# A change to a kernel

A Trainium2 kernel in Tile. Each change is traced through the code before it is run; then its result is given, and at the end why.

## The inputs

From the reference program:

~~~python
D_MODEL = 2048
BATCH = 1
SEQ = 256
DEPTH = 2
MEM_LEN = 256
EPS = 1e-6
ROPE_THETA = 10000.0
POOL_WINDOWS = (2, 4, 8, 16)
POOL_GROUPS = len(POOL_WINDOWS)
POOL_GC = D_MODEL // POOL_GROUPS
N_HEADS = 16
HEAD_DIM = D_MODEL // N_HEADS
IDX_HEADS = 16
IDX_DIM = 64
TOPK_MAX = 256
Q_BLOCK = 128
X_HEADS = 4
X_HEAD_DIM = 128
FFN_HIDDEN = ((8 * D_MODEL + 3 * 256 - 1) // (3 * 256)) * 256
ATTN_SPLITS = (N_HEADS * HEAD_DIM, HEAD_DIM, HEAD_DIM, IDX_HEADS * IDX_DIM, IDX_DIM, IDX_HEADS)
ATTN_IN = sum(ATTN_SPLITS)
N_POOL_LAYERS = (DEPTH + 1) // 2
N_ATTN_LAYERS = DEPTH // 2
HEAD_DIM_2 = 64
HALF_DIM = HEAD_DIM_2 // 2
N_MIXERS = 4
N_HEADS_PER_MIXER = 8
MIX_WIDTH = N_MIXERS * N_HEADS_PER_MIXER * HEAD_DIM_2
IN_COLS = 4 * MIX_WIDTH + N_HEADS_PER_MIXER
N_QK_NORMED = 3
RMS_EPS = 1e-6
DILATED_SEGMENTS = ((128, 1), (512, 4), (2048, 16))
MOBA_BLOCK = 256
MOBA_TOPK = 3
MOBA_Q_CHUNK = 64
NEG = -1e30
SCALE = HEAD_DIM_2 ** -0.5
_drawn_inputs = setup_inputs
def setup_inputs(seed=0):
    out = dict(first_inputs(seed))
    for name, value in second_inputs(seed + 1).items():
        if name != "x":
            out[name + "_2"] = value
    return out
def setup_inputs(seed=0):
    import zlib
    import numpy as np
    out = dict(_drawn_inputs(seed))
    spreads = {}
    factors = {'norm_xattn': 7.207,
     'norm_memory': 5.672,
     'norm_gain_2': 4.979,
     'q_norm_gain_2': 8.0,
     'k_norm_gain_2': 8.0}
    for name, (base, spread) in spreads.items():
        noise = np.random.default_rng([zlib.crc32(name.encode()), seed]).standard_normal(out[name].shape)
        drawn = base * np.exp(spread * noise) if base else spread * noise
        out[name] = jnp.asarray(drawn.astype(out[name].dtype))
    for name, factor in factors.items():
        out[name] = (out[name] * factor).astype(out[name].dtype)
    return out
~~~

## The kernel

This version passes the check below. Parts that the changes do not touch are left out, as marked.

~~~python
from contextlib import ExitStack
import numpy as np
import concourse.bacc as bacc
import concourse.bass as bass
import concourse.tile as tile
from concourse import mybir
from concourse.bass_utils import run_bass_kernel_spmd
F32 = mybir.dt.float32
F32R = mybir.dt.float32r
I32 = mybir.dt.int32
AF = mybir.ActivationFunctionType
OP = mybir.AluOpType
AX = mybir.AxisListType
S = 256
D = 2048
KC = 16
# ... lines 17 to 20 left out
RAW_BUFS, HL_BUFS = 4, 4
STAGES = ("pool", "x0", "f0", "dsa", "x1", "f1", "b0", "b1")
G_MIX, G_XA, G_FFN, G_MEM, G_FIN, G_2, G_PS = 0, 2, 4, 6, 7, 8, 10
C_ID, C_COLS, N_C1 = 0, 1, 2
C_CAUS, N_CD = 0, 3
# ... lines 26 to 28 left out
def _plan():
    p = []
    st = set(STAGES)
# ... lines 32 to 44 left out
    def ffn(i):
        h = 0
        for n in HB_PARTS:
            for j in range(h, h + n):
                p.append((("fg", i, j), 2048))
                p.append((("fu", i, j), 2048))
            for m in range(16):
                p.append((("fo", i, h, m), n * 128))
            h += n
    def dsa():
        p.append((("dki",), 1280))
        for j in range(8):
            p.append((("dqi", j), 2048))
        p.append((("dk",), 2048))
        p.append((("dv",), 2048))
        for j in range(16):
            p.append((("dq", j), 2048))
        for part in range(2):
            for j in range(8):
                p.append((("do", part, j), 2048))
    def blk(i):
        for j in range(16):
            p.append((("bg", i, j), 2048))
        p.append((("bf", i), 128))
        for m in (0, 2, 1, 3):
            for k in ("bq", "bk", "bv"):
                for j in range(4):
                    p.append(((k, i, m, j), 2048))
        for m in range(16):
            p.append((("bo", i, m), 12 * 128))
        for j in range(4):
            p.append((("bo2", i, j), 2048))
# ... lines 77 to 80 left out
    if "pool" in st:
        for g in range(4):
            p.append((("pw", g), 2048))
    if "x0" in st:
        xatt(0)
    if "f0" in st:
        ffn(0)
    if "dsa" in st:
        dsa()
    if "x1" in st:
        xatt(1)
    if "f1" in st:
        ffn(1)
    if "b0" in st:
        blk(0)
    if "b1" in st:
        blk(1)
    return p
class Net:
    def __init__(self, ctx, tc, A):
# ... lines 101 to 113 stand in the diff
            return A["w_" + k][key[1], key[2]]
        if k == "pw":
            return A["w_pw"][key[1]]
        if k == "fg":
            return A["w_fi"][key[1], key[2]]
        if k == "fu":
            return A["w_fi"][key[1], 44 + key[2]]
        if k == "fo":
            _, i, h, m = key
            n = dict(zip((0, 16, 32), HB_PARTS))[h]
            return A["w_fo"][i, m][:, h * 128:(h + n) * 128]
        if k in ("dki", "dk", "dv"):
            return A["w_" + k]
        if k in ("dqi", "dq"):
            return A["w_" + k][key[1]]
        if k == "do":
            return A["w_do"][key[1], key[2]]
        if k == "bg":
            return A["w_bg"][key[1], key[2]]
        if k == "bf":
            return A["w_bf"][key[1]]
        if k in ("bv", "bq", "bk"):
            return A["w_" + k][key[1], key[2], key[3]]
        if k == "bo":
            return A["w_bo"][key[1], key[2]]
        if k == "bo2":
            return A["w_bo2"][key[1], key[2]]
        raise KeyError(key)
    def _dma_to(self, n):
        while self.nd < min(n, len(self.plan)):
            key, o, f = self.plan[self.nd]
            t = self.wpool.tile([128, TF], F32, name="wraw", bufs=RAW_BUFS)
            self.nc.sync.dma_start(t[:, :f], self._wap(key)[:, o:o + f])
            self.raw[self.nd] = t
            self.nd += 1
# ... lines 149 to 170 stand in the diff
        return (*self.curt, o % tf)
    BUFS = {"t": 8, "fs2": 2, "P": 4, "PT": 3, "sq2": 4, "ny": 4, "rx": 4, "rot": 1, "QK": 3, "V2": 2}
    def tmp(self, tag="t", shape=(128, 256), dt=F32):
        pool = self.tpool if tag == "t" or shape[-1] <= 16 else self.ph
        return pool.tile(list(shape), dt, name=tag, tag=tag, bufs=self.BUFS.get(tag, 3))
    def hb(self, c, dt=F32R):
        return self.big.tile([128, 512], dt, name=f"hb{c}", tag=f"hb{c}", bufs=1)
    def ps(self, name):
        return self.psum.tile([128, 512], F32, name=name, tag=name, bufs={"mm": 3, "s": 2, "t": 2, "o": 1}[name])
    def ident(self, a=0, b=128):
        return self.cst[a:b, a:b]
    def tick(self):
        for g in list(self.gens):
            try:
                next(g)
            except StopIteration:
                self.gens.remove(g)
        if self.feed is not None:
            self.feed()
    def drain(self):
        while self.gens:
            self.tick()
# ... lines 193 to 198 stand in the diff
            hi, lo, o = self.w(key, off + i * 128)
            nc.tensor.matmul(ps, hi[:, o:o + 128], x, start=(i == 0), stop=False, skip_group_check=True)
            nc.tensor.matmul(ps[:, 256:512], lo[:, o:o + 128], x[:, 0:256], start=False,
# ... lines 202 to 207 stand in the diff
        for i, x in enumerate(xs):
            hi, lo, o = self.w(key, off + i * 128)
            p = ps[:, 0:256]
            nc.tensor.matmul(p, hi[:, o:o + 128], x[:, 0:256], start=(first and i == 0), stop=False)
            nc.tensor.matmul(p, hi[:, o:o + 128], x[:, 256:512], start=False, stop=False)
# ... lines 213 to 218 stand in the diff
            nc.tensor.matmul(ps[0:n, :], hi[:, o:o + n], x, start=(i == 0), stop=False, skip_group_check=True)
            nc.tensor.matmul(ps[0:n, 256:512], lo[:, o:o + n], x[:, 0:256], start=False,
# ... lines 221 to 226 stand in the diff
            wh, wl = hi[:, o:o + n], lo[:, o:o + n]
            for b in range(2):
                xh, xl = x[:, b * 128:b * 128 + 128], x[:, 256 + b * 128:256 + b * 128 + 128]
# ... lines 230 to 235 stand in the diff
        else:
            self.evq.append(fn)
            try:
                next(self.stat)
            except StopIteration:
                self.stat = None
# ... lines 242 to 244 left out
    def summed(self, ps, n=128):
        nc = self.nc
        b = self.tmp()
        nc.scalar.activation(b[0:n], ps[0:n, 256:512], AF.Copy)
        t = self.tmp()
        nc.vector.tensor_add(t[0:n], ps[0:n, 0:256], b[0:n])
        return t[0:n]
    def scaled(self, ps, R, out, n=128):
        self.nc.gpsimd.tensor_tensor(out, self.summed(ps, n), R[0:n], op=OP.mult)
    def unit(self, key, xs, fn):
# ... lines 255 to 269 stand in the diff
        if fast:
            nc.scalar.activation(q, src, AF.Square)
        else:
            nc.gpsimd.tensor_tensor(q, src, src, op=OP.mult)
        if not first:
            nc.gpsimd.tensor_tensor(acc, acc, q, op=OP.add)
    def rsqrt(self, y, v, n):
        nc = self.nc
        h = self.tmp("rsh", (128, n))
        i = self.tmp("rsi", (128, n), I32)
        t = self.tmp("rst", (128, n))
        nc.vector.tensor_scalar(h, v, -0.5, None, op0=OP.mult)
        nc.vector.tensor_scalar(i, v.bitcast(I32), 1, None, op0=OP.arith_shift_right)
        nc.vector.tensor_scalar(y.bitcast(I32), i, -1.0, float(0x5F3759DF), op0=OP.mult, op1=OP.add)
        for _ in range(4):
            nc.vector.tensor_mul(t, y, y)
            nc.vector.tensor_mul(t, t, h)
            nc.vector.scalar_tensor_tensor(y, t, 1.5, y, op0=OP.add, op1=OP.mult)
# ... lines 288 to 293 left out
    def bcast(self, out, r):
# ... lines 295 to 299 left out
        nc.scalar.activation(out, p[:, 0:256], AF.Copy)
    def norm_gen(self, acc, Rn, Rb):
        p = self.rowsum(acc)
        v = self.tmp("rsv", (128, 2))
        self.nc.vector.tensor_scalar(v, p, 1.0 / D, EPS, op0=OP.mult, op1=OP.add)
        self.rsqrt(Rn, v, 2)
        yield
        self.bcast(Rb, Rn)
    def norm2_gen(self, acc, acc2, Rn, Rb, X1b):
# ... lines 309 to 313 left out
        nc.vector.tensor_scalar(v, p, 1.0 / D, EPS, op0=OP.mult, op1=OP.add)
        self.rsqrt(r1, v, 2)
        p = self.rowsum(acc2)
# ... lines 317 to 319 left out
        nc.vector.tensor_scalar(v, v, 1.0, EPS, op0=OP.mult, op1=OP.add)
        self.rsqrt(r2, v, 2)
        nc.vector.tensor_mul(Rn, r1, r2)
        yield
        self.bcast(Rb, Rn)
        self.bcast(X1b, r1)
    def gain(self, n, c):
        return self.gains[:, n * 16 + c:n * 16 + c + 1]
    def prep(self, nxt, m, fast=False):
        if nxt is None:
            return
        x = self.XT[:, m, :]
        if nxt == "out":
            if m % 4 == 3:
# ... lines 334 to 352 stand in the diff
            self.stat = self.norm2_gen(self.acc, self.acc2, self.Rn, self.Rb, self.X1b)
        else:
            self.stat = self.norm_gen(self.acc, self.Rn, self.Rb)
    def resid(self, ps, m, nxt):
        nc = self.nc
# ... lines 358 to 360 left out
        self.prep(nxt, m)
    def resid_m(self, ps, m, nxt):
        x = self.XT[:, m, :]
        self.nc.vector.tensor_add(x, ps[:, 0:256], x)
        self.prep(nxt, m, True)
    QB = ((0, 128), (128, 384))
    def scores(self, fill, mask=None, maskr=None):
        nc = self.nc
        s = self.ps("s")
        P = self.tmp("P", (128, 384))
        fill(s)
        src = s
        if mask is not None:
            nc.vector.tensor_add(P, s[:, 0:384], mask)
            src = P
        nm = self.tmp("nm", (128, 2))
        sums = self.tmp("sums", (128, 2))
        for b, (lo, hi) in enumerate(self.QB):
            nc.vector.tensor_reduce(nm[:, b:b + 1], src[:, lo:hi], axis=AX.X, op=OP.max, negate=True)
            nc.scalar.activation(P[:, lo:hi], src[:, lo:hi], AF.Exp, bias=nm[:, b:b + 1], scale=1.0,
                                 accum_out=sums[:, b:b + 1])
        return P, sums
    def normed(self, ps):
        nc = self.nc
        P, sums = ps
        rec = self.tmp("rec", (128, 2))
        nc.vector.reciprocal(rec, sums)
        for b, (lo, hi) in enumerate(self.QB):
            nc.vector.tensor_scalar(P[:, lo:hi], P[:, lo:hi], rec[:, b:b + 1], None, op0=OP.mult)
        return P
    def turned(self, P):
        nc = self.nc
        pt = self.ps("t")
        for c in (0, 128, 256):
            nc.tensor.transpose(pt[:, c:c + 128], P[:, c:c + 128], self.ident())
        PT = self.tmp("PT", (128, 384))
        nc.scalar.activation(PT, pt[:, 0:384], AF.Copy)
        return PT
    def weighted(self, outs, Vs, PTs):
        nc = self.nc
        for o, V, PT in zip(outs, Vs, PTs):
            nc.tensor.matmul(o, V(0), PT[:, 0:256], start=True, stop=False, skip_group_check=True)
        for o, V, PT in zip(outs, Vs, PTs):
            nc.tensor.matmul(o[:, 128:256], V(1), PT[:, 256:384], start=False, stop=True, skip_group_check=True)
    def pair_gen(self, fills, Vs, outs, done, mask=None):
        a = self.scores(fills[0], mask)
        yield
        P0 = self.normed(a)
        a = self.scores(fills[1], mask)
        yield
        T0 = self.turned(P0)
        P1 = self.normed(a)
        yield
        T1 = self.turned(P1)
        yield
        o = outs()
        self.weighted(o, Vs, (T0, T1))
        done(o)
    def mem_prep(self, mload):
# ... lines 420 to 433 stand in the diff
        nc = self.nc
        KT = self.kvp[i].tile([128, 4, 256], F32, name=f"KT{i}")
        self.KT[i] = KT
        def ev(ps, j):
            nc.vector.scalar_tensor_tensor(KT[:, j, :], self.summed(ps), 128.0 ** -0.5, self.Mb, op0=OP.mult,
                                           op1=OP.mult)
        for j in range(4):
            self.unit(("xk", i, j), self.M, lambda ps, j=j: ev(ps, j))
    def kv_v(self, i, stat=None):
# ... lines 443 to 446 left out
        for j in range(4):
            self.mm_n(pp, ("xv", i, j), self.M[4 * j:4 * j + 4], 512, j == 0, j == 3)
            if stat is not None and j >= 2:
                next(stat, None)
            self.tick()
        for b in range(2):
            nc.vector.tensor_scalar(VN[:, b, :], pp[b], self.Mn[:, b:b + 1], None, op0=OP.mult)
    def pool_gen(self, pm):
# ... lines 455 to 462 stand in the diff
        yield
        for g in range(4):
            win = 2 << g
            for hf in range(2):
                c0 = 4 * g + 2 * hf
                h = cur = pm.tile([128, 2, 272], F32, name="pc", tag="pc", bufs=4)
                nc.vector.memset(cur[:, :, 0:16], 0.0)
                nc.gpsimd.tensor_tensor(cur[:, :, 16:272], self.XT[:, c0:c0 + 2, :],
                                        self.Rb[:, None, :].to_broadcast([128, 2, 256]), op=OP.mult)
# ... lines 472 to 476 left out
                while sh < win:
                    nx = pm.tile([128, 2, 272], F32, name="pc", tag="pc", bufs=4)
                    if 2 * sh < win:
                        nc.vector.memset(nx[:, :, 0:16], 0.0)
                    nc.vector.tensor_add(nx[:, :, 16:272], cur[:, :, 16:272], cur[:, :, 16 - sh:272 - sh])
                    cur = nx
                    sh *= 2
                d = pm.tile([128, 2, 256], F32, name="pd", tag="pd", bufs=1)
                nc.vector.tensor_mul(d, cur[:, :, 16:272], cnt[:, g:g + 1, :].to_broadcast([128, 2, 256]))
# ... lines 486 to 492 stand in the diff
            for c in range(4):
                m = 4 * g + c
                ps = self.mm_m(("pw", g), c * 512, self.X[4 * g:4 * g + 4])
                x = self.XT[:, m, :]
                self.nc.vector.scalar_tensor_tensor(x, ps[:, 0:256], self.gain(G_PS, m), x, op0=OP.mult,
                                                    op1=OP.add)
            for c in range(4):
                self.prep(nxt, 4 * g + c, True)
# ... lines 501 to 506 stand in the diff
                             start=True, stop=True)
        nm = self.tmp("nm", (128, 2))
        nc.vector.tensor_reduce(nm, s.rearrange("p (b k) -> p b k", b=2), axis=AX.X, op=OP.max, negate=True)
        P = self.tmp("P", (128, 512))
        sums = self.tmp("sums", (128, 2))
        for b in range(2):
            nc.scalar.activation(P[:, b * 256:b * 256 + 256], s[:, b * 256:b * 256 + 256], AF.Exp,
                                 bias=nm[:, b:b + 1], scale=1.0, accum_out=sums[:, b:b + 1])
        rec = self.tmp("rec", (128, 2))
        nc.vector.reciprocal(rec, sums)
        for b in range(2):
            nc.vector.tensor_scalar(P[:, b * 256:b * 256 + 256], P[:, b * 256:b * 256 + 256],
                                    rec[:, b:b + 1], None, op0=OP.mult)
        yield
        pt = self.ps("t")
        for b in range(2):
            for k in range(2):
                nc.tensor.transpose(pt[:, k * 256 + b * 128:k * 256 + b * 128 + 128],
                                    P[:, b * 256 + k * 128:b * 256 + k * 128 + 128], self.ident())
        PT = self.tmp("PT", (128, 512))
        nc.scalar.activation(PT, pt, AF.Copy)
        yield
        o = self.ps("o")[:, 0:256]
# ... lines 530 to 538 stand in the diff
            self.kv_k(i)
        self.O = [None] * 4
        self.softmax_tables()
# ... lines 542 to 555 stand in the diff
        h0 = 0
        for n in HB_PARTS:
            H = [None] * n
            for j in range(n):
                st = {}
                def ev_g(ps, st=st):
                    g = self.tmp()
                    nc.gpsimd.tensor_tensor(g, self.summed(ps), self.Rb, op=OP.mult)
                    sg = self.tmp()
                    nc.scalar.activation(sg, g, AF.Silu)
                    s2 = self.tmp("fs2")
                    nc.gpsimd.tensor_tensor(s2, sg, self.Rb, op=OP.mult)
                    st["s"] = s2
                def ev_u(ps, st=st, j=j, H=H):
                    h = self.tmp()
                    nc.vector.tensor_mul(h, self.summed(ps), st["s"])
                    H[j] = self.hb(j)
                    self.split(H[j], h)
# ... lines 574 to 587 stand in the diff
        parts, rest = [], two_pi
        for _ in range(3):
            q = 2.0 ** (7 - np.floor(np.log2(rest)))
            parts.append(float(np.floor(rest * q) / q))
            rest -= parts[-1]
        parts.append(float(np.float32(rest)))
        magic = 1.5 * 2 ** 23
        pi_below = float(np.nextafter(np.float32(np.pi), np.float32(0)))
        for name, col in (("a", 0), ("i", 1)):
            inv = self.cst[:, C_COLS * 128 + 2 * col:C_COLS * 128 + 2 * col + 1]
            sgn = self.cst[:, C_COLS * 128 + 2 * col + 1:C_COLS * 128 + 2 * col + 2]
            ang = self.tmp()
            nc.vector.tensor_scalar(ang, pf, inv, None, op0=OP.mult)
            k = self.tmp()
            nc.vector.tensor_scalar(k, ang, float(1.0 / two_pi), magic, op0=OP.mult, op1=OP.add)
# ... lines 603 to 610 stand in the diff
            nc.vector.tensor_scalar(sn, sn, sgn, None, op0=OP.mult)
            b = self.tmp()
            nc.vector.tensor_scalar(b, ang, -1.0, None, op0=OP.mult)
            nc.vector.tensor_tensor(b, b, ang, op=OP.min)
# ... lines 615 to 620 stand in the diff
            nc.sync.dma_start(rot[a:a + half], x[a + half:a + 2 * half])
            nc.sync.dma_start(rot[a + half:a + 2 * half], x[a:a + half])
        yield
        c = x.shape[1]
        cb, sb = (t[0:n, None, :].to_broadcast([n, c, 256]) for t in (cs, sn))
        nc.gpsimd.tensor_tensor(x, x, cb, op=OP.mult)
        nc.vector.tensor_tensor(rot, rot, sb, op=OP.mult)
        yield
        nc.vector.tensor_add(x, x, rot)
        if then:
            then()
    def dsa(self, nxt):
# ... lines 633 to 641 stand in the diff
        QI = dp.tile([128, 8, 256], F32, name="QI")
        WI = dp.tile([128, 2, 16], F32, name="WI")
        VT = dp.tile([128, 256], F32, name="VT")
        VA = dp.tile([128, 2, 128], F32, name="VA")
        MASK = dp.tile([128, 384], F32R, name="MASK")
        QA, O = [None] * 16, [None] * 16
        st = {"qi": 0}
        ready = []
        ps = self.mm_few(("dki",), 80)
        def ev_ki(ps):
            self.scaled(ps, self.Rb, KW[:, 0, :], 80)
# ... lines 653 to 655 left out
            def gen():
# ... lines 657 to 661 left out
                yield
                yield from self.rope_gen(KW[0:64, 0:1, :], KW[0:64, 1:2, :], 32, *self.ropes["i"], then, 64)
            self.gens.append(gen())
        self.after(lambda: ev_ki(ps))
        self.tick()
        def ev_qi(ps, j):
            self.scaled(ps, self.Rb, QI[:, j, :])
            if j % 4 == 3:
# ... lines 670 to 672 left out
                self.gens.append(self.rope_gen(QI[:, j - 3:j + 1, :], rot, 32, *self.ropes["i"], then))
        for j in range(8):
            self.unit(("dqi", j), self.X, lambda ps, j=j: ev_qi(ps, j))
            if j == 5:
                self.gens.append(self.index_gen(st, QI, KI, WI, MASK, cd))
        def ev_k(ps):
            self.scaled(ps, self.Rb, KA[:, 0, :])
            def then():
                nc.vector.tensor_scalar(KA[:, 0, :], KA[:, 0, :], 128.0 ** -0.5, None, op0=OP.mult)
            self.gens.append(self.rope_gen(KA[:, 0:1, :], KA[:, 1:2, :], 64, *self.ropes["a"], then))
        self.unit(("dk",), self.X, ev_k)
        def ev_v(ps):
            self.scaled(ps, self.Rb, VT)
            def gen():
# ... lines 687 to 691 left out
                yield
            self.gens.append(gen())
        self.unit(("dv",), self.X, ev_v)
        def heads_gen(h):
# ... lines 696 to 707 left out
            yield
            P = [self.normed(x) for x in a]
            yield
            T = [self.turned(x) for x in P]
            yield
# ... lines 713 to 715 left out
            for r in range(2):
                O[h + r] = self.hb(h + r)
                self.split(O[h + r], o[:, r * 256:r * 256 + 256])
        def feed():
            if st.get("mask") and ready and st["next"] + 1 in ready:
                self.gens.append(heads_gen(st["next"]))
# ... lines 722 to 724 left out
        def ev_q(ps, j):
            self.scaled(ps, self.Rb, QA[j][:, 0, :])
            self.gens.append(self.rope_gen(QA[j][:, 0:1, :], QA[j][:, 1:2, :], 64, *self.ropes["a"],
                                           lambda: ready.append(j)))
        for j in range(16):
            QA[j] = self.big.tile([128, 2, 256], F32, name=f"qa{j}", tag=f"hb{j}", bufs=1)
            self.unit(("dq", j), self.X, lambda ps, j=j: ev_q(ps, j))
            if j == 0:
                self.softmax_tables()
        while O[7] is None:
            self.tick()
        for part in range(2):
            if part:
# ... lines 738 to 743 stand in the diff
                    self.resid(ps, 2 * t + c, nxt if part else None)
                self.tick()
    def index_gen(self, st, QI, KI, WI, MASK, cd):
        nc = self.nc
        acc = self.ph.tile([128, 384], F32, name="iacc")
        nc.vector.tensor_copy(acc, cd)
        h = 0
        while h < 16:
            if st["qi"] * 8 <= h:
                yield
                continue
            rels = []
            for r in range(2):
# ... lines 757 to 761 left out
                rel = self.tmp("P", (128, 384))
                nc.scalar.activation(rel, s[:, 0:384], AF.Relu)
                rels.append(rel)
            yield
            for r in range(2):
                for b, (lo, hi) in enumerate(self.QB):
                    nc.vector.scalar_tensor_tensor(acc[:, lo:hi], rels[r][:, lo:hi], WI[:, b, h + r:h + r + 1],
                                                   acc[:, lo:hi], op0=OP.mult, op1=OP.add)
            h += 2
        for r in range(8):
            for b, (lo, hi) in enumerate(self.QB):
                m8 = self.tmp("m8", (128, 8))
                nc.vector.max(m8, acc[:, lo:hi])
                nc.vector.match_replace(acc[:, lo:hi], m8, acc[:, lo:hi], -3e38)
            if r % 3 == 2:
                yield
        nc.vector.tensor_scalar(acc, acc, -2e38, NEG, op0=OP.is_gt, op1=OP.mult)
        nc.vector.tensor_add(MASK, acc, cd)
        st["mask"] = True
    def hn_gen(self, x, gain, put):
# ... lines 782 to 784 left out
        yield
# ... lines 786 to 788 left out
        nc.scalar.activation(y, p, AF.Ln, scale=1.0 / 64, bias=self.eps)
        nc.scalar.activation(y, y, AF.Exp, scale=-0.5)
# ... lines 791 to 802 left out
        ps = self.mm_few(("bf", i), 8)
# ... lines 804 to 808 left out
        nc.scalar.activation(l, l, AF.Exp, scale=-1.0)
# ... lines 810 to 816 left out
    def block2(self, i, nxt):
        nc = self.nc
        bp = self.ph
        first = self.fin
# ... lines 821 to 872 left out
        for m in (0, 2, 1, 3):
# ... lines 874 to 879 left out
            def forget_rows(qk, T=T):
                t = T[qk] = bp.tile([128, 8, 256], F32, name=("QF", "KF")[qk], tag="QK", bufs=3)
                cum_b = self.cum[64:72, None, :].to_broadcast([8, 8, 256])
                lo, hi = ((64, 96), (96, 64))[qk]
# ... lines 884 to 889 left out
            def pairs_ready(m=m, T=T, V=V):
                for j in range(4):
                    pairs.append(lambda j=j: pair(m, j, T[0], T[1], V))
            def ev(ps, qk, j, m=m, T=T, left=left, roped=roped, V=V):
                if m == 1:
                    if qk == 0:
                        nc.vector.scalar_tensor_tensor(T[0][:, j, :], self.summed(ps), 0.125, self.Rb,
                                                       op0=OP.mult, op1=OP.mult)
                    else:
                        self.scaled(ps, self.Rb, T[1][:, j, :])
                    return
                x = rx[:, j, :] if m == 3 else T[qk][:, j, :]
                self.scaled(ps, self.Rb, x)
# ... lines 903 to 907 left out
                def put(gain, y):
                    if m == 3:
                        for r in range(2):
                            sl = slice(64 * r, 64 * r + 64)
                            nc.vector.scalar_tensor_tensor(T[qk][0:64, 2 * j + r, :], x[sl], gain[sl], y[sl],
                                                           op0=OP.mult, op1=OP.mult)
                    else:
                        nc.vector.scalar_tensor_tensor(x, x, gain, y, op0=OP.mult, op1=OP.mult)
                        left[qk] -= 1
                        if left[qk] == 0:
                            rot = self.tmp("rot", (128, 4, 256))
                            self.gens.append(self.rope_gen(T[qk], rot, 32, self.c2(C_COS, 2), self.c2(C_SIN, 2),
                                                           roped_one))
                self.gens.append(self.hn_gen(x, self.hg[:, g:g + 1], put))
            for qk in range(2):
                if m == 3:
                    forget_rows(qk)
                for j in range(4):
                    self.unit(("bq" if qk == 0 else "bk", i, m, j), self.X, lambda ps, qk=qk, j=j: ev(ps, qk, j))
            pp = [self.ps("mm"), self.ps("mm")]
            for j in range(4):
                self.mm_n(pp, ("bv", i, m, j), self.X[4 * j:4 * j + 4], 512, j == 0, j == 3)
                self.tick()
            nc.vector.tensor_scalar(V[:, 0, :], pp[0], self.Rn[:, 0:1], None, op0=OP.mult)
            nc.scalar.activation(V[:, 1, :], pp[1], AF.Copy, scale=self.Rn[:, 1:2])
            if m in (1, 3):
# ... lines 934 to 945 stand in the diff
        nc = self.nc
        zs, ls = [], []
        def score(r):
            q, k = qks[r]
            z = self.ps("st"[r])
# ... lines 951 to 956 left out
            a = self.tmp("P", (128, 384))
            nc.scalar.activation(a, z[:, 0:384], AF.Abs)
            nc.scalar.activation(a, a, AF.Exp, scale=-1.0)
            nc.scalar.activation(a, a, AF.Ln, bias=1.0)
            zs.append(z)
            ls.append(a)
        def logs(r):
            nc.vector.scalar_tensor_tensor(ls[r], zs[r][:, 0:384], 0.0, ls[r], op0=OP.max, op1=OP.add)
        def weights(r):
# ... lines 966 to 972 left out
            PT = self.tmp("PT", (128, 384))
            nc.scalar.activation(PT, z[:, 0:384], AF.Exp)
            return PT
        score(0)
        yield
        logs(0)
        score(1)
        yield
        T0 = weights(0)
        logs(1)
        yield
        T1 = weights(1)
        yield
# ... lines 986 to 988 left out
    def run(self):
        nc, tc, ctx, A = self.nc, self.tc, self.ctx, self.A
        st = STAGES
        ctx.enter_context(tc.manual_schedule())
        cp = ctx.enter_context(tc.tile_pool(name="const", bufs=1))
        self.stats = ctx.enter_context(tc.tile_pool(name="stats", bufs=1))
        self.tpool = ctx.enter_context(tc.tile_pool(name="tmp", bufs=2))
        self.psum = ctx.enter_context(tc.tile_pool(name="ps", bufs=1, space=bass.MemoryType.PSUM))
        self.wpool = ctx.enter_context(tc.tile_pool(name="w", bufs=1))
        self.big = big = ctx.enter_context(tc.tile_pool(name="big", bufs=1))
        self.XT = big.tile([128, KC, S], F32, name="XT")
        XOP = big.tile([128, KC, 512], F32R, name="XOP")
        self.X = [XOP[:, c, :] for c in range(KC)]
# ... lines 1002 to 1006 left out
        self.gfin2 = cp.tile([128, 16], F32, name="gfin2")
# ... lines 1008 to 1010 left out
        self.acc2 = cp.tile([128, 256], F32, name="acc2")
        nc.sync.dma_start(self.gains, A["gains"])
# ... lines 1013 to 1015 left out
        first = {"pool": "stat", "x0": G_XA, "f0": G_FFN, "dsa": G_MIX + 1, "x1": G_XA + 1, "f1": G_FFN + 1,
                 "b0": "fin", "b1": G_2 + 1}
        def begin():
            nc.sync.dma_start(self.cst, A["consts"])
            nc.sync.dma_start(self.hg, A["hgain"])
            nc.sync.dma_start(self.fbias, A["fbias"])
            nc.scalar.activation(self.identr, self.ident(), AF.Copy)
            nc.vector.tensor_scalar(self.hg[:, 0::2], self.hg[:, 0::2], 0.125, None, op0=OP.mult)
            nc.vector.tensor_mul(self.gfin2, self.gains[:, G_FIN * 16:G_FIN * 16 + 16],
# ... lines 1025 to 1032 stand in the diff
        def phase(name):
            return tc.tile_pool(name=name, bufs=1)
        with phase("b1") as self.b1:
            self.KT, self.VN = {}, {}
            with ExitStack() as c0:
                self.kvp = [c0.enter_context(phase("kv0")), self.b1]
                if "x0" in st or "x1" in st:
                    with phase("mload") as mload:
                        self.mem_prep(mload)
                begin()
                with phase("poolmix") as pm:
                    if "pool" in st:
                        self.gens.append(self.pool_gen(pm))
                    if "x0" in st:
                        self.kv_v(0, self.norm_gen(self.macc, self.Mn, self.Mb))
                        self.kv_k(0)
                        self.kv_k(1)
                    elif "x1" in st:
                        for _ in self.norm_gen(self.macc, self.Mn, self.Mb):
                            pass
                    self.drain()
                    if "pool" in st:
                        self.pool_mix(nxt("pool"))
# ... lines 1056 to 1067 stand in the diff
            if "f1" in st:
                with phase("ff1") as self.ph:
                    self.ffn(1, nxt("f1"))
        if "b0" in st or "b1" in st:
            with phase("b2") as self.ph:
                self.cst2 = self.ph.tile([128, N_C2 * 128], F32, name="cst2")
                nc.sync.dma_start(self.cst2, A["consts2"])
                self.stickr = self.ph.tile([128, 128], F32R, name="stickr")
                self.diagr = self.ph.tile([128, 128], F32R, name="diagr")
                m = self.tmp()
                nc.sync.dma_start(m, A["masks"])
                nc.scalar.activation(self.stickr, m[:, 0:128], AF.Copy)
                nc.scalar.activation(self.diagr, m[:, 128:256], AF.Copy)
                self.fin = "b0" in st
                if "b0" in st:
                    self.block2(0, nxt("b0"))
                if "b1" in st:
                    self.block2(1, nxt("b1"))
def _consts():
# ... lines 1087 to 1099 left out
    mult = ((dist >= 0) & (dist <= 128)) * 1 + ((dist >= 0) & (dist % 4 == 0)) + ((dist >= 0) & (dist % 16 == 0))
# ... lines 1101 to 1103 left out
    return {
        "consts": blocks(N_C1, a=(C_ID, np.eye(128)), b=(C_COLS, cols)),
        "constd": blocks(N_CD, a=(C_CAUS, caus), b=(C_CAUS + 2, caus)),
        "consts2": blocks(
# ... lines 1108 to 1110 left out
            g=(C_COS, np.cos(ang)), h=(C_SIN, np.sin(ang) * sgn[:, None])),
# ... lines 1112 to 1115 left out
def _cols(w, lo=0, hi=None):
# ... lines 1117 to 1170 left out
def _build(arrays):
    nc = bacc.Bacc("TRN2", target_bir_lowering=False, num_devices=1)
    A = {n: nc.dram_tensor(f"in_{n}_dram", v.shape, mybir.dt.from_np(v.dtype), kind="ExternalInput").ap()
         for n, v in arrays.items()}
    A["out"] = nc.dram_tensor("out_0_dram", (128, KC, S), F32, kind="ExternalOutput").ap()
# ... lines 1176 to 1186 left out
~~~

## The check

Each version is built for the chip and then run in the instruction-level simulator with its race detector on. The run must end, and the outputs must be finite and agree with the reference within bounds. A version can fail by a data race, a semaphore race, a deadlock, NaN or inf, wrong values, a read of memory that it has not written, or a refusal by the build. The simulator fills memory that was never written with NaN and refuses most reads of bytes that still belong to an earlier tile. Tile gives a tile its slot at its first write; tiles of one tag take their slots in the order in which the code first writes them, while other ready work may be reordered; a deadlock over slots is found when the kernel is built.

## Change 1, to the kernel above

~~~diff
--- before.py
+++ after.py
@@ -101,13 +101,14 @@
         self.tc, self.nc, self.A = tc, tc.nc, A
         self.ctx = ctx
         self.plan = [(key, o, min(_tf(key), f - o)) for key, f in _plan() for o in range(0, f, _tf(key))]
-        self.nd = self.ns = self.nx = 0
+        self.nd = self.ns = self.nl = self.nx = 0
         self.raw, self.hl = {}, {}
         self.cur = None
         self.gens = []
         self.evq = []
         self.stat = None
         self.feed = None
+        self.late, self.soon = [], []
     def _wap(self, key):
         k, A = key[0], self.A
         if k in ("xk", "xv", "xq", "xo"):
@@ -149,22 +150,29 @@
     def _split_to(self, n):
         while self.ns < min(n, len(self.plan)):
             self._dma_to(self.ns + 1)
-            key, o, f = self.plan[self.ns]
+            f = self.plan[self.ns][2]
             t = self.raw.pop(self.ns)
             hi = self.wpool.tile([128, TF], F32R, name="whi", bufs=HL_BUFS)
+            self.nc.scalar.activation(hi[:, :f], t[:, :f], AF.Copy)
+            self.hl[self.ns] = (hi, t, f)
+            self.ns += 1
+    def _lo_to(self, n):
+        while self.nl < min(n, len(self.plan)):
+            self._split_to(self.nl + 1)
+            hi, t, f = self.hl[self.nl]
             lo = self.wpool.tile([128, TF], F32R, name="wlo", bufs=HL_BUFS)
-            self.nc.scalar.activation(hi[:, :f], t[:, :f], AF.Copy)
             self.nc.vector.tensor_sub(lo[:, :f], t[:, :f], hi[:, :f].bitcast(F32))
-            self.hl[self.ns] = (hi, lo)
-            self.ns += 1
+            self.hl[self.nl] = (hi, lo)
+            self.nl += 1
     def w(self, key, o):
         tf = _tf(key)
         want = (key, o // tf * tf)
         if self.cur != want:
             i = self.nx
             assert self.plan[i][:2] == want, (self.plan[i], want)
+            self._lo_to(i + HL_BUFS - 1)
             self._split_to(i + HL_BUFS)
-            self._dma_to(i + HL_BUFS + RAW_BUFS)
+            self._dma_to(i + HL_BUFS - 1 + RAW_BUFS)
             self.nx += 1
             self.cur = want
             self.curt = self.hl.pop(i)
@@ -193,6 +201,7 @@
     def softmax_tables(self):
         self.nc.scalar.preload_act_table_set("natural_log_exp_and_others")
     def mm_t(self, key, off, xs):
+        self.flush(1)
         nc, ps = self.nc, self.ps("mm")
         n = len(xs)
         for i, x in enumerate(xs):
@@ -202,6 +211,7 @@
                              stop=(i == n - 1), skip_group_check=True)
         return ps
     def mm_m(self, key, off, xs, ps=None, first=True, last=True):
+        self.flush(1)
         nc = self.nc
         ps = ps or self.ps("mm")
         n = len(xs)
@@ -213,6 +223,7 @@
             nc.tensor.matmul(p, lo[:, o:o + 128], x[:, 0:256], start=False, stop=(last and i == n - 1))
         return ps
     def mm_few(self, key, n):
+        self.flush(1)
         nc, ps = self.nc, self.ps("mm")
         for i, x in enumerate(self.X):
             hi, lo, o = self.w(key, i * n)
@@ -221,6 +232,7 @@
                              stop=(i == KC - 1), skip_group_check=True)
         return ps
     def mm_n(self, pp, key, xs, n, first=True, last=True):
+        self.flush(1)
         nc = self.nc
         for i, x in enumerate(xs):
             hi, lo, o = self.w(key, i * n)
@@ -230,6 +242,11 @@
                 nc.tensor.matmul(pp[b], xh, wh, start=(first and i == 0), stop=False)
                 nc.tensor.matmul(pp[b], xh, wl, start=False, stop=False)
                 nc.tensor.matmul(pp[b], xl, wh, start=False, stop=(last and i == len(xs) - 1))
+    def flush(self, keep=0):
+        while self.soon:
+            self.soon.pop(0)()
+        while len(self.late) > keep:
+            self.late.pop(0)()
     def after(self, fn):
         if self.stat is None:
             fn()
@@ -255,15 +272,17 @@
         ps = self.mm_t(key, 0, xs)
         self.after(lambda: fn(ps))
         self.tick()
-    def split(self, out, src, scale=None):
-        nc = self.nc
+    def split(self, out, src, scale=None, late=False):
+        nc = self.nc
+        hi, lo = out[:, 0:256], out[:, 256:512]
         if scale is None:
-            nc.scalar.activation(out[:, 0:256], src, AF.Copy)
-            nc.vector.tensor_sub(out[:, 256:512], src, out[:, 0:256].bitcast(F32))
+            nc.scalar.activation(hi, src, AF.Copy)
+            fn = lambda: nc.vector.tensor_sub(lo, src, hi.bitcast(F32))
         else:
-            nc.scalar.activation(out[:, 0:256], src, AF.Copy, scale=scale)
-            nc.vector.scalar_tensor_tensor(out[:, 256:512], src, scale, out[:, 0:256].bitcast(F32),
-                                           op0=OP.mult, op1=OP.subtract)
+            nc.scalar.activation(hi, src, AF.Copy, scale=scale)
+            fn = lambda: nc.vector.scalar_tensor_tensor(lo, src, scale, hi.bitcast(F32), op0=OP.mult,
+                                                        op1=OP.subtract)
+        (self.late if late else self.soon).append(fn)
     def sq_acc(self, acc, src, first, fast=False):
         nc = self.nc
         q = acc if first else self.tmp()
@@ -334,19 +353,21 @@
                 self.nc.sync.dma_start(self.A["out"][:, m - 3:m + 1, :], self.XT[:, m - 3:m + 1, :])
             return
         if nxt == "fin":
-            g = self.tmp()
-            self.nc.gpsimd.tensor_scalar(g, x, self.gain(G_FIN, m), None, op0=OP.mult)
-            self.split(self.X[m], x, self.gfin2[:, m:m + 1])
+            self.split(self.X[m], x, self.gfin2[:, m:m + 1], True)
             self.sq_acc(self.acc, x, m == 0)
-            self.sq_acc(self.acc2, g, m == 0)
+            q = self.tmp() if m else self.acc2
+            self.nc.scalar.activation(q, x, AF.Square, scale=self.gain(G_FIN, m))
+            if m:
+                self.nc.gpsimd.tensor_tensor(self.acc2, self.acc2, q, op=OP.add)
             return
         if nxt != "stat":
-            self.split(self.X[m], x, self.gain(nxt, m))
+            self.split(self.X[m], x, self.gain(nxt, m), True)
         self.sq_acc(self.acc, x, m == 0, fast and m % 2 == 1 or nxt == "stat")
     def new_norm(self):
         self.Rn = self.stats.tile([128, 2], F32, name="Rn", tag="Rn", bufs=2)
         self.Rb = self.stats.tile([128, 256], F32, name="Rb", tag="Rb", bufs=2)
     def start_norm(self, kind=None):
+        self.flush()
         self.new_norm()
         if kind == "fin":
             self.X1b = self.stats.tile([128, 256], F32, name="X1b", tag="X1b", bufs=1)
@@ -420,14 +441,21 @@
         nc = self.nc
         self.M = [self.hb(m) for m in range(16)]
         self.macc = self.b1.tile([128, 256], F32, name="macc")
+        ts = []
         for q in range(4):
             t = mload.tile([128, 4, 256], F32, name="mraw", tag="mraw", bufs=4)
             nc.sync.dma_start(t, self.A["memT"][:, q * 4:q * 4 + 4, :])
+            ts.append(t)
             self._dma_to(q + 1)
+        for q in range(4):
             for c in range(4):
                 m = q * 4 + c
-                self.split(self.M[m], t[:, c, :], self.gain(G_MEM, m))
-                self.sq_acc(self.macc, t[:, c, :], m == 0)
+                self.split(self.M[m], ts[q][:, c, :], self.gain(G_MEM, m), True)
+                self.sq_acc(self.macc, ts[q][:, c, :], m == 0)
+                self.flush(1)
+            self._split_to(q + 1)
+            self._lo_to(q + 1)
+        self.flush()
         self.Mn = self.b1.tile([128, 2], F32, name="Mn")
         self.Mb = self.b1.tile([128, 256], F32, name="Mb")
     def kv_k(self, i):
@@ -455,8 +483,12 @@
         nc = self.nc
         cnt = pm.tile([128, 4, 256], F32, name="cnt")
         nc.sync.dma_start(cnt, self.A["cnt"])
-        for _ in range(4):
-            yield
+        yield
+        for m in range(KC):
+            self.prep("stat", m)
+            if m % 8 == 7:
+                yield
+        yield
         self.new_norm()
         for _ in self.norm_gen(self.acc, self.Rn, self.Rb):
             yield
@@ -486,7 +518,9 @@
                 nc.vector.tensor_sub(d, d, hk[:, :, 16:272])
                 for c in range(2):
                     self.split(self.X[c0 + c], d[:, c, :], self.gain(G_MIX, c0 + c))
-                yield
+                self.flush()
+                if g > 1 or hf:
+                    yield
     def pool_mix(self, nxt):
         for g in range(4):
             pss = []
@@ -501,6 +535,8 @@
     def xatt_gen(self, i, h, Q):
         nc = self.nc
         KT, VN = self.KT[i], self.VN[i]
+        if h < 3 or i == 0:
+            yield
         s = self.ps("s")
         for b in range(2):
             nc.tensor.matmul(s[:, b * 256:b * 256 + 256], Q[:, b * 128:b * 128 + 128], KT[:, h, :],
@@ -530,9 +566,11 @@
         for k in range(2):
             nc.tensor.matmul(o, VN[:, k, h * 128:h * 128 + 128], PT[:, k * 256:k * 256 + 256],
                              start=(k == 0), stop=(k == 1))
-        self.O[h] = self.hb(h) if i else self.oxp.tile([128, 512], F32R, name=f"ox{h}")
-        self.split(self.O[h], o)
+        O = self.O
+        O[h] = self.hb(h) if i else self.oxp.tile([128, 512], F32R, name=f"ox{h}")
+        self.split(O[h], o)
     def xattn(self, i, nxt):
+        nc = self.nc
         self.start_norm()
         if i not in self.KT:
             self.kv_v(i)
@@ -542,14 +580,25 @@
         for h in range(4):
             Q = self.tmp("rx")
             def ev(ps, Q=Q, h=h):
-                self.scaled(ps, self.Rb, Q)
+                nc.vector.tensor_mul(Q, self.summed(ps), self.Rb)
                 self.gens.append(self.xatt_gen(i, h, Q))
             self.unit(("xq", i, h), self.X, ev)
         if i == 0:
             self.kv_v(1)
-        self.drain()
+            self.drain()
+        pss = {}
+        while self.gens:
+            if self.O[2] is not None and not pss:
+                self.flush()
+                pss = {m: self.mm_m(("xo", i, 0), m * 512, self.O[0:3], last=False) for m in range(2)}
+            self.tick()
+        self.flush()
         for m in range(16):
-            self.resid_m(self.mm_m(("xo", i, m // 4), m % 4 * 512, self.O), m, nxt)
+            if m in pss:
+                ps = self.mm_m(("xo", i, 0), m * 512 + 384, self.O[3:4], pss[m], first=False)
+            else:
+                ps = self.mm_m(("xo", i, m // 4), m % 4 * 512, self.O)
+            self.resid_m(ps, m, nxt)
     def ffn(self, i, nxt):
         nc = self.nc
         self.start_norm()
@@ -574,14 +623,18 @@
                 self.unit(("fg", i, h0 + j), self.X, ev_g)
                 self.unit(("fu", i, h0 + j), self.X, ev_u)
             last = h0 + n == 44
+            self.flush()
             for m in range(16):
                 self.unit(("fo", i, h0, m), H, lambda ps, m=m: self.resid(ps, m, nxt if last else None))
             h0 += n
-    def rope_tables(self):
-        nc = self.nc
-        pi = self.tmp("P", (128, 256), I32)
+    def rope_gen0(self):
+        nc = self.nc
+        self.cd = self.rt.tile([128, N_CD * 128], F32, name="cd")
+        nc.sync.dma_start(self.cd, self.A["constd"])
+        pi = self.rt.tile([128, 256], I32, name="pi")
         nc.sync.dma_start(pi, self.A["positions"].to_broadcast([128, 256]))
-        pf = self.tmp("PT")
+        pf = self.rt.tile([128, 256], F32, name="pf")
+        yield
         nc.vector.tensor_copy(pf, pi)
         self.ropes = {}
         two_pi = 2.0 * np.pi
@@ -603,8 +656,8 @@
             nc.vector.tensor_scalar(k, k, -magic, None, op0=OP.add)
             for part in parts:
                 nc.vector.scalar_tensor_tensor(ang, k, -part, ang, op0=OP.mult, op1=OP.add)
-            sn = self.ph.tile([128, 256], F32, name="sin" + name)
-            cs = self.ph.tile([128, 256], F32, name="cos" + name)
+            sn = self.rt.tile([128, 256], F32, name="sin" + name)
+            cs = self.rt.tile([128, 256], F32, name="cos" + name)
             a = self.tmp()
             nc.vector.tensor_scalar(a, ang, pi_below, -pi_below, op0=OP.min, op1=OP.max)
             nc.scalar.activation(sn, a, AF.Sin)
@@ -615,6 +668,7 @@
             nc.vector.tensor_scalar(b, b, float(np.pi / 2), None, op0=OP.add)
             nc.scalar.activation(cs, b, AF.Sin)
             self.ropes[name] = (cs, sn)
+            yield
     def rope_gen(self, x, rot, half, cs, sn, then=None, n=128):
         nc = self.nc
         for a in range(0, n, 2 * half):
@@ -633,9 +687,7 @@
         nc = self.nc
         self.start_norm()
         dp = self.ph
-        cd = dp.tile([128, N_CD * 128], F32, name="cd")
-        nc.sync.dma_start(cd, self.A["constd"])
-        self.rope_tables()
+        cd = self.cd
         KW = dp.tile([80, 2, 256], F32, name="KW")
         KI = dp.tile([128, 256], F32, name="KI")
         KA = dp.tile([128, 2, 256], F32, name="KA")
@@ -738,6 +790,7 @@
                 while O[15] is None:
                     self.tick()
                 self.feed = None
+            self.flush()
             for t in range(8):
                 for c in range(2):
                     ps = self.mm_t(("do", part, t), c * 1024, O[8 * part:8 * part + 8])
@@ -934,12 +987,14 @@
                 pairs_ready()
         while any(y is None for y in Y[0:12]):
             self.tick()
+        self.flush()
         for m in range(16):
             self.resid(self.mm_t(("bo", i, m), 0, Y[0:12]), m, None)
             self.tick()
         while pairs or self.gens:
             self.tick()
         self.feed = None
+        self.flush()
         for m in range(16):
             self.resid_m(self.mm_m(("bo2", i, m // 4), m % 4 * 512, Y[12:16]), m, nxt)
     def stick_gen(self, qks, Vs, outs, done):
@@ -1025,8 +1080,10 @@
                                  self.gains[:, G_2 * 16:G_2 * 16 + 16])
             for q in range(4):
                 nc.sync.dma_start(self.XT[:, 4 * q:4 * q + 4, :], A["xT"][:, 4 * q:4 * q + 4, :])
-            for m in range(KC):
-                self.prep(first[st[0]], m)
+            if st[0] != "pool":
+                for m in range(KC):
+                    self.prep(first[st[0]], m)
+                self.flush()
         def nxt(s):
             k = st.index(s) + 1
             return first[st[k]] if k < len(st) else "out"
@@ -1056,12 +1113,16 @@
                 if "x0" in st:
                     with phase("ox") as self.oxp, phase("xa0") as self.ph:
                         self.xattn(0, nxt("x0"))
-            if "f0" in st:
-                with phase("ff0") as self.ph:
-                    self.ffn(0, nxt("f0"))
-            if "dsa" in st:
-                with phase("dsa") as self.ph:
-                    self.dsa(nxt("dsa"))
+            with phase("rt") as self.rt:
+                if "dsa" in st:
+                    self.gens.append(self.rope_gen0())
+                if "f0" in st:
+                    with phase("ff0") as self.ph:
+                        self.ffn(0, nxt("f0"))
+                self.drain()
+                if "dsa" in st:
+                    with phase("dsa") as self.ph:
+                        self.dsa(nxt("dsa"))
             if "x1" in st:
                 with phase("xa1") as self.ph:
                     self.xattn(1, nxt("x1"))
~~~

### Trace

**Step 1. Hunks in order.**
- `__init__`: adds `nl`, `late`, `soon`.
- `_split_to` / `_lo_to` / `w`: weight `hi` and `lo` are made apart; tags `wraw`, `whi`, `wlo`, 4 slots each.
- `mm_t`, `mm_m`, `mm_few`, `mm_n`: `self.flush(1)` comes first.
- `flush`: empties `soon`, trims `late`.
- `split`: ACT writes the high half; the DVE low half becomes a closure.
- `prep`: late splits; "fin" squares on ACT with a scale operand. `start_norm`: flushes.
- `mem_prep`: four `mraw` loads first, then splits and early weights.
- `pool_gen`: statistics move in; flush per half group. `begin`: skips them for "pool".
- `xatt_gen`: one more leading yield; `split(O[h], o)` from PSUM tag `o`.
- `xattn`: Q product on DVE; partial sums in `pss`; flushes.
- `ffn`, `dsa`, `block2`: flushes before consumers.
- `rope_gen0`: generator, pool `rt`, `cd` moved; `run` opens `rt`.

**Step 2. Weight ring.** For trip i, `_lo_to(i + HL_BUFS - 1)` gives lows through i+2, `_split_to(i + HL_BUFS)` highs through i+3, `_dma_to(i + 7)` raws through i+6.
At i=0: lows 0..2, highs 0..3, raws 0..6; raw 6 takes the slot of raw 2, whose low is already emitted. At i=10: raw 16 replaces raw 12, and lows reach 12. High 13 replaces high 9, whose matmuls precede the change to chunk 10. At the end `min(n, len(self.plan))` bounds all three. `_lo_to` turns the triple into a pair before `w` pops entry i, since lows reach i+2. The ring closes.

**Step 3. Late closures.** Does a late subtraction read `XT` after it changes again, or leave X unready? In `prep` the source is `self.XT[:, m, :]`, final for the stage, and `start_norm` begins with `self.flush()`. Each later `mm_*` leaves at most one pending. In `mem_prep` the four `mraw` tiles have four slots and a full flush ends it. In `pool_gen`, `pd` has one slot and `self.flush()` precedes the next `pd`. Closed by those lines.

**Step 4. Statistics.** With "pool" first, `self.prep("stat", m)` runs for m=0..15 inside `pool_gen` before `norm_gen(self.acc, ...)`; m=0 writes `acc` directly. In "fin", m=0 writes `acc2`, others add through `q`. ACT takes a `[128,1]` scale, as the Trainium skill's ScalarE page states. No operand is in PSUM for GpSimd.

**Step 5. Rope.** `rope_gen0` writes `cd` and `pi`, then the tables in `rt`. `self.drain()` completes it before `dsa` reads `self.cd` and `self.ropes`. `rt` outlives both phases. The space total cannot be formed from the printed lines; the growth across `ff0` is about 7.5 KiB.

**Step 6. `pss`.** For m=0, a first call over `O[0:3]` uses offsets 0, 128, 256 with start and no stop; the second uses 384 with `first=False`, stop. Separate `mm` tiles are separate banks, so neither start clears the other's bits. Chunks m=0..3 share key `("xo", i, 0)`, and no other weight intervenes.
Running i=1: h0 and h1 start together after the norm, h2 and h3 one unit later each. h3 lacks the first yield and ends in the tick that ends h2, so `self.gens` is then empty and `pss` stays empty on this count. Either path is sound.

**Step 7. `soon` closures whose source is PSUM.** Tag `o` has one slot: `"o": 1`. `split(O[h], o)` emits only the ACT copy; the DVE subtraction, a reader of `o`, stays in `soon` until the next `flush`. `tick` contains no flush. Can a second `o` be written before that flush?
Xattn i=0, all heads with the leading yield:
- Unit 0: event queued, `next(self.stat)` reaches its yield.
- Unit 1: the stat ends; lines 242 to 244 are left out and presumably run the queue, so generators h0 and h1 both start, first yield.
- Unit 2: h0, h1 score; h2 starts.
- Unit 3: h0, h1 transpose; h2 scores; h3 starts.
- `kv_v(1)`, j=0: `mm_n`, then `tick`: h0 writes `o`, ACT copies, sub0 is queued; h1 writes a second `o`; h2 transposes; h3 scores.
- j=1: `mm_n` flushes, emitting sub0 and sub1.

So h1's matmul needs the slot of h0's `o`, released only after sub0, which the code emits later.

**Step 8. Is that a cycle?** Emission order on PE: o(h1) matmul, then h2's transposes, then h3's score matmul. On DVE: h3's `tensor_reduce(nm, s...)`, reciprocal and scaling, then sub0.
o(h1) waits for sub0 (slot); sub0 stands behind h3's reduce in the DVE queue; that reduce waits for h3's scores; those stand behind o(h1) on PE. The four edges close a circle if the engines keep the code's order. The kernel enters `tc.manual_schedule()`, and its hand-interleaved generators are consistent with that.
If ready work may instead overtake, sub0 needs only its own `o` and high half, and h3's scores could pass o(h1); the circle opens.

**Step 9. Same pattern in the i=1 case and elsewhere.** For i=1, h0 and h1 end in one tick, but no DVE work lies between and the flush, since h3 has already scored; DVE reaches sub0 directly, so only waiting results.
In `dsa`, `while O[7] is None: self.tick()` runs ticks without a flush; `heads_gen` splits from its `o`, and later head pairs may normalise on DVE while an earlier subtraction is still in `soon`. The o allocation there is in left-out lines. `block2`'s `while any(y is None for y in Y[0:12])` has the same outline, with its splits left out too.

**Step 10. Temporaries under `soon`.** In `ev_u`, h is a `t` tile of 8 slots. Next writes before the flush are few: one tick of the rope generator may make 4 per table, and the following `mm_t` flushes. Eight slots suffice. The H reads in `fo` come after `self.flush()`.

**Step 11. Weighing.** Data order, values and the weight ring hold on the printed lines. The one open place is the deferred read of the single `o` bank: h1's matmul waits on a subtraction emitted behind DVE work that itself needs later PE work. With the code's order kept under `manual_schedule`, the build should find a slot deadlock, first in xattn 0. A scheduler that lets the subtraction overtake would pass. The forecast leans to the deadlock.

Verdict before the run: it deadlocks (chance of passing: 40 in 100).

### Result

The version deadlocked.

~~~text
DeadlockException: Deadlock detected!
Tile o_1723 (needed by I-1724, InstMatmult from kernel.py::567) is waiting for a slot of tag 'o' (without tag= or offset=, a tile's tag is its name) of pool 'ps' (bufs=1); all of that tag's slots are held by o_1718.
Tile wraw_1754 (needed by I-1755, InstDMACopy from kernel.py::147) is waiting for a slot of tag 'wraw' (without tag= or offset=, a tile's tag is its name) of pool 'w' (bufs=4); all of that tag's slots are held by wraw_1607, wraw_1629, wraw_1686, wraw_1704.
If the tiles on a line above must be live at the same time, raise bufs= for their tag or give some of them another tag.
  line 1244, in kernel: nc = _build(arrays)
  line 1237, in _build: with ExitStack() as outer:
~~~

## Trying a fix

Steps 7 and 8 found this. `o_1718` is one head's output bank; `o_1723`, wanted by matmul `I-1724`, is the next head's. The raw-weight wait of `wraw_1754` is likely secondary. A repair must emit queued PSUM reads before any new PSUM tile, wherever it is requested.

~~~diff
--- before.py
+++ after.py
@@ -185,4 +185,6 @@
         return self.big.tile([128, 512], dt, name=f"hb{c}", tag=f"hb{c}", bufs=1)
     def ps(self, name):
+        while self.soon:
+            self.soon.pop(0)()
         return self.psum.tile([128, 512], F32, name=name, tag=name, bufs={"mm": 3, "s": 2, "t": 2, "o": 1}[name])
     def ident(self, a=0, b=128):
~~~

Every PSUM tile comes through `ps`, as far as printed, so the subtraction reading one `o` now precedes the next `o` matmul, in `xatt_gen` and `dsa`. Late splits stay deferred, and no tile or slot is added. The wait on `wraw` should vanish with the blocked queue. What remains is what the deadlock may have hidden in left-out lines. That leaves passing likely. Chance of passing: 80 in 100.

The patched version passed the check.

The run confirms that the slot wait and the `wraw` wait are gone, and that the spaces fit; the patched version was not run on a chip. The patch cures the fault. It flushes `soon` at every PSUM tag, more order than `o` needs, and gives up some deferral at `s` and `t`. So the try's "must" was too strict: emitting the subtraction before the next write that takes the slot of `o` is enough. That `dsa` takes its output through `ps` was a guess at left-out lines 713 to 715. The gain for `dsa` and `block2` was not tested alone.

## Why change 1 failed

The deciding rule: a slot is free only after its last reader, and here an engine keeps the order in which the code emits. The first half comes from the tile rules, the second is supported by the message. Before the change `split` emitted the subtraction at once, so the last read of one `o` always stood ahead of the next head's first write.

On a chip. The build stops while the instructions are being ordered, so no program exists and nothing reaches a chip.

The trace in hindsight. The forecast was right, and by the right cause. Steps 7 and 8 decided it.

One count in step 2 is false: at i=0 the lows are 0..3, not 0..2, because `mem_prep` has already run `self._lo_to(q + 1)` up to q=3; the ring still closes.

Step 7's "presumably run the queue" rested on left-out lines; the message agrees with it. Step 8's doubt about overtaking is settled here: the subtraction did not overtake. The failing version's build does not show whether step 9's `dsa` and `block2` cases would stall, and both rest on left-out lines; in the patched version any tile taken through `ps` empties `soon` first.

To carry over. When a change defers a read of a tile, check that the read is emitted before the first write that takes the tile's slot again; for a tag with one slot, that is the tag's next first write. If it is not, follow what stands before it on its own engine for a wait on work behind that write.
